# A change to a kernel

A Trainium2 kernel in raw Bass. Each change is traced through the code before it is run; then its result is given, and at the end why.

## The inputs

From the reference program:

~~~python
D_MODEL = 1024
BATCH = 1
SEQ = 128
DEPTH = 1
DEC_BATCH = 1
DEC_SEQ = 256
PAST_LEN = 128
GRID_W = 64
EPS = 1e-6
GLA_HEADS = 4
GLA_DK = 64
GLA_DV = 128
GLA_GATE_RANK = 16
GLA_GATE_NORM = 16.0
GLA_CHUNK = 32
GLA_KEY_W = GLA_HEADS * GLA_DK
GLA_VAL_W = GLA_HEADS * GLA_DV
MLA_HEADS = 4
Q_LORA = 256
KV_LORA = 128
NOPE_DIM = 64
ROPE_DIM = 32
V_DIM = 128
QK_DIM = NOPE_DIM + ROPE_DIM
MLA_OUT_W = MLA_HEADS * V_DIM
ROPE_THETA = 10000.0
ATTN_BLOCK = 128
MIX_W = GLA_VAL_W + MLA_OUT_W
IN_WIDTHS = (GLA_KEY_W, GLA_KEY_W, GLA_VAL_W, GLA_VAL_W, GLA_GATE_RANK, GLA_GATE_RANK, Q_LORA, KV_LORA, ROPE_DIM)
D_IN = sum(IN_WIDTHS)
N_EXPERTS = 64
TOP_K = 8
N_GROUPS = 8
TOPK_GROUPS = 4
D_EXPERT = 256
ROUTED_SCALE = 2.5
MOE_BLOCK = 128
kernel_name = 'hybrid_gla_mla_moe_diffusion_step'
~~~

The reference program's inputs, by name, type and shape:

~~~text
x_prompt: float32 [1, 128, 1024]
x_sample: float32 [1, 256, 1024]
c: float32 [1, 1024]
state_gla_fwd: float32 [1, 1, 4, 64, 128]
state_gla_bwd: float32 [1, 1, 4, 64, 128]
cache_mla_ckv: float32 [1, 1, 128, 128]
cache_mla_krope: float32 [1, 1, 128, 32]
c_ctx: float32 [1024]
w_ada: float32 [1, 1024, 6144]
b_ada: float32 [1, 6144]
g_norm1: float32 [1, 1024]
g_norm2: float32 [1, 1024]
w_in: float32 [1, 1024, 1984]
w_gk_fwd: float32 [1, 16, 256]
b_gk_fwd: float32 [1, 256]
w_gk_bwd: float32 [1, 16, 256]
b_gk_bwd: float32 [1, 256]
g_gla_out: float32 [1, 128]
g_q_lora: float32 [1, 256]
w_uq: float32 [1, 256, 384]
g_kv_lora: float32 [1, 128]
w_ukv: float32 [1, 128, 768]
g_qk_q: float32 [1, 96]
g_qk_k: float32 [1, 96]
w_out: float32 [1, 1024, 1024]
w_router: float32 [1, 1024, 64]
b_router: float32 [1, 64]
w_exp_gate: float32 [1, 64, 1024, 256]
w_exp_up: float32 [1, 64, 1024, 256]
w_exp_down: float32 [1, 64, 256, 1024]
w_sh_gate: float32 [1, 1024, 256]
w_sh_up: float32 [1, 1024, 256]
w_sh_down: float32 [1, 256, 1024]
~~~

## The kernel

This version passes the check below. Parts that the changes do not touch are left out, as marked.

~~~python
from contextlib import ExitStack
import numpy as np
import concourse.bass as bass
from concourse import mybir
F32 = mybir.dt.float32
F32R = mybir.dt.float32r
BF16 = mybir.dt.bfloat16
I32 = mybir.dt.int32
ALU = mybir.AluOpType
ACT = mybir.ActivationFunctionType
AX = mybir.AxisListType
P = 128
D = 1024
NC = D // P
NT = 3
TOK = NT * P
# ... lines 17 to 21 left out
NE, NG, TOPG, TOPK, DE = 64, 8, 4, 8, 256
# ... lines 23 to 26 left out
SLOT = 64
QTR = 32
QPU = P // QTR
PAIR = 2 * P
WIDE = 13
PINNED = (0, 1)
FREE = NE - len(PINNED)
NMAIN = NE // 2
NOVER = 56
NUNIT = NMAIN + NOVER // 2
UNITS = NUNIT + 2
NJOB = NE + NOVER
QMAIN, QOVER = NMAIN * QPU, 2 * NOVER
GCOL = 2 * QPU + 2
def shape_constants():
    i = np.arange(P)
    ident = np.eye(P, dtype=np.float32)
    before = (i[:, None] <= i[None, :]).astype(np.float32)
    after = (i[:, None] >= i[None, :]).astype(np.float32)
    strict = (i[:, None] < i[None, :]).astype(np.float32)
    half = ROPE // 4
# ... lines 48 to 56 left out
    earlier = np.broadcast_to((np.arange(NG)[None, :] < np.arange(NG)[:, None]).reshape(1, NG * NG), (P, NG * NG))
    over = np.broadcast_to(np.arange(NOVER).astype(np.float32), (P, NOVER))
    percol = np.arange(P)[:, None]
    last = 2 * NE * TOK
    key = -np.arange(NE).astype(np.float32)
    key[list(PINNED)] = -last * np.arange(1, len(PINNED) + 1)
    minus = np.broadcast_to(key, (P, NE))
    slots = np.where(np.isin(i, PINNED), SLOT + QTR, SLOT)[:, None]
    unit, quarter = np.arange(NMAIN)[:, None], np.arange(QPU)[None, :]
    wide = (unit > 0) & (unit <= WIDE)
    first = quarter < np.where(wide, 3, 2)
    ranks = np.where(first, unit - 1, FREE - unit)
    ranks[0] = np.where(first[0], FREE, FREE + 1)
    rankof = np.broadcast_to(ranks.reshape(1, -1), (P, QMAIN))
    turned = np.array([0, 2, 1, 0])[None, :]
    within = np.where(wide, turned, quarter % 2).reshape(1, -1)
    qoff = np.broadcast_to(QTR * np.concatenate([within, (np.arange(QOVER) % 2)[None]], 1), (P, QMAIN + QOVER))
    step = np.broadcast_to(SLOT * np.arange(TOK // SLOT), (P, TOK // SLOT))
    four = np.broadcast_to(4 * np.arange(NOVER // 4), (P, NOVER // 4))
# ... lines 76 to 95 stand in the diff
for _n, _w in (("g_gla_out", GDV), ("g_q_lora", QL), ("g_kv_lora", KL), ("g_qk_q", QK), ("g_qk_k", QK), ("b_router", NE)):
    RW[_n] = (_o, _w)
# ... lines 98 to 103 left out
def build(nc, A, O):
    ctx = ExitStack()
    with ctx:
        base = (nc.sbuf_base + 63) // 64 * 64
        def at(name, off, shape, dt=F32):
            return nc.alloc_sbuf_tensor_at(name, shape, dt, offset=base + int(off * KB))
        def sem(name):
            return ctx.enter_context(nc.semaphore(name))
# ... lines 112 to 160 left out
        ident, strict, ones = (keep[:, k * P:(k + 1) * P] for k in range(3))
# ... lines 162 to 172 left out
        def sm(*shape):
            n = int(np.prod(shape))
            a = small[:, small_used[0]:small_used[0] + n]
            small_used[0] += n
            if len(shape) == 2:
                a = a.rearrange("p (a b) -> p a b", b=shape[1])
            if len(shape) == 3:
                a = a.rearrange("p (a b c) -> p a b c", b=shape[1], c=shape[2])
            return a
# ... lines 182 to 205 left out
        ps = ctx.enter_context(nc.psum_tensor("ps", [P, 8, 512], F32))
# ... lines 207 to 212 left out
        S = {n: sem(n) for n in names}
# ... lines 214 to 218 left out
        xtmp = at("xtmp", 118, [P, D])
        w_router = at("w_router", 122, [P, NC, NE])
        x1 = at("x1", 46, [P, NT, D])
# ... lines 222 to 229 stand in the diff
        sh_a = [at(f"sh_a{t}", 58 + t, [P, DE]) for t in range(NT)]
        sh_aT = [at(f"sh_aT{t}", (201, 202, 123)[t], [P, 2, P]) for t in range(NT)]
        acc = at("acc", 34, [P, NT, D])
# ... lines 233 to 235 left out
        jobs = at("jobs", 9.5, [1, NJOB + 2], I32)
# ... lines 237 to 242 left out
        xs = at("xs", 62, [P, NC, PAIR])
# ... lines 244 to 247 left out
        first_pick = at("first_pick", 193, [P, NT, P], F32R)
# ... lines 249 to 255 left out
        def lc(n):
            return late[:, LCW[n][0]:LCW[n][0] + LCW[n][1]]
# ... lines 258 to 263 stand in the diff
            n = int(np.prod(shape))
            a = rt[:, rt_used[0]:rt_used[0] + n]
# ... lines 266 to 285 left out
        pcmp = rtile(NOVER // 4)
        slots = sm(4)
# ... lines 288 to 293 stand in the diff
        ss3, v3, r3, t3 = sm(NT), sm(NT), sm(NT), sm(NT)
# ... lines 295 to 302 stand in the diff
        gu_in = [sem(f"gu_in{k}") for k in range(2)]
        dn_in = [sem(f"dn_in{k}") for k in range(2)]
# ... lines 305 to 339 left out
        SPLIT = WIDE // 2 + 1
        AFTER = (5, SPLIT, 9)
# ... lines 342 to 348 left out
        def _(sp):
# ... lines 350 to 477 left out
            n_pairs = sp.value_load(jobs[0:1, NJOB:NJOB + 1], min_val=NMAIN // 2, max_val=NUNIT // 2)
# ... lines 479 to 487 left out
        def _(pe):
            def mm(out, l, r, first, last):
                return nc.tensor.matmul(out, l, r, start=first, stop=last)
# ... lines 491 to 569 left out
            first, second = range(NC // 2), range(NC // 2, NC)
# ... lines 571 to 786 left out
            def shared_up(t, cs=range(NC)):
                if cs[0] == 0:
                    pe.wait_ge(S["shgu_in"], 32)
                    pe.wait_ge(S["wo_sb"], wo_no[f"sg{t}"] - 2)
                o = wbank(f"sg{t}")
                for c in cs:
                    last = mm(o, h2T[:, c, t * P:(t + 1) * P], w_shgu[:, :, c, :], c == 0, c == NC - 1)
                if cs[-1] == NC - 1:
                    last.then_inc(S["wo_done"], 1)
# ... lines 796 to 801 left out
            def open_rest(n):
                if rest_no[n] > 3:
                    pe.wait_ge(S["rest_taken"], rest_no[n] - 3)
                return rbank(n)
            def shared_down(t):
                pe.wait_ge(S["shd_in"], 16)
                for n in range(2):
# ... lines 809 to 811 left out
                    last.then_inc(S["rest_done"], 1)
# ... lines 813 to 844 left out
            def gate_slots(first, bank=3):
                for k in range(first == 0, 2) if isinstance(first, int) else range(2):
                    for t in range(NT):
# ... lines 848 to 853 stand in the diff
            for t in range(NT):
                for b in range(t + 1):
# ... lines 856 to 863 left out
            mm(o[0:NE, NE:NE + 2], lc("minus")[0:1], ident[0:1, 0:2], False, True).then_inc(S["misc_done"], 1)
# ... lines 865 to 867 left out
            mm(o[0:1, 0:NE].rearrange("p (u j) -> p u j", j=2), lc("percol")[0:NE],
               ownm[0:NE].rearrange("e (u q) -> e u q", q=QPU)[:, :, 0::QPU - 1], True, True).then_inc(S["misc_done"], 1)
            pe.wait_ge(S["misc_sb"], freed_no["pos"])
            for n, z in (("tabP", posp), ("tabG", weight)):
                o = open_misc(n)
                if n == "tabG":
                    pe.wait_ge(S["weight_ready"], NT)
                for t in range(NT):
                    last = nc.tensor.transpose(o[0:NE, t * P:(t + 1) * P], z[:, t, :], ident)
                last.then_inc(S["misc_done"], 1)
            pe.wait_ge(S["first_pick"], 1)
# ... lines 879 to 885 stand in the diff
                o = open_misc(n)
# ... lines 887 to 892 left out
            shared_up(2, range(3, NC))
            pe.wait_ge(S["pick_ready"], 1)
# ... lines 895 to 900 stand in the diff
                mm(o[0:1, 0:NOVER], lc("percol")[0:NE], owner[0:NE], True, True)
                mm(o[0:1, NOVER:NOVER + 1], ntile[0:NE], ones[0:NE, 0:1], True, True).then_inc(S["rest_done"], 1)
                halves = owner[0:NE].unsqueeze(2).to_broadcast([NE, NOVER, 2])
# ... lines 904 to 908 left out
                last.then_inc(S["rest_done"], 1)
                o = open_rest("overK")
                for t in range(NT):
# ... lines 912 to 942 stand in the diff
            def down(p, half, wide):
                u = 2 * p + half
                pe.wait_ge(S["ast_ready"], u + 2)
# ... lines 946 to 952 left out
            def scatter(p, half, ks, rest_rows=0):
                i = 2 * p + half
                pe.wait_ge(S["place_ready"], i + 1)
                pe.wait_ge(S["yl_done"], 2 * i + 2)
# ... lines 957 to 968 stand in the diff
                                  ys[:, z, n * 512:(n + 1) * 512], z == 0, z == 1)
                    last.then_inc(S["scat_done"], 1)
            def scaled(k, unit, opens):
                n, t = last_order[k]
                h = slice(n * 512, (n + 1) * 512)
                if opens:
                    mm(ps[:, last_bank[k], :], place[:, unit, t * P:(t + 1) * P], yhigh[:, min(t, 1), h], True, False)
                    return mm(ps[:, last_bank[k], :], place[:, unit, t * P:(t + 1) * P], ylow[:, min(t, 1), h], False, False)
                return mm(ps[:, last_bank[k], :], place[:, unit, t * P:(t + 1) * P].bitcast(F32), yscaled[:, min(t, 1), h], False, True)
            pe.sem_inc(S["turned"], 1)
# ... lines 979 to 1045 stand in the diff
            final = pe.value_load(jobs[0:1, NJOB + 1:NJOB + 2], min_val=NMAIN // 2 - 1, max_val=NUNIT // 2 - 1)
            with pe.Fori(AFTER[2], final) as p:
                pair(p, False, AFTER_TILE[2])
# ... lines 1049 to 1064 stand in the diff
                down(p, 1, False)
                pe.wait_ge(S["place_ready"], 2 * p + 3)
# ... lines 1067 to 1070 left out
        def _(act):
            chain = [0]
            def own(i):
                chain[0] += 1
                i.then_inc(S["act_chain"], 1)
                act.wait_ge(S["act_chain"], chain[0])
# ... lines 1077 to 1082 left out
            def take(n, out, w=512, rowsn=P, scale=None):
                act.wait_ge(S["proj_done"], proj_no[n] + 1)
                i = pbank(n, w)[0:rowsn]
                if scale is None:
                    nc.scalar.copy(out, i).then_inc(S["proj_sb"], 1)
# ... lines 1088 to 1096 left out
            act.sem_inc(S["rn_ln"], 1)
            root(v1, t1, r1)
            for c in range(NC):
                act.wait_ge(S["xT_done"], c + 1)
                nc.scalar.copy(hT[:, c, :], ps[:, 4 + c % 4, 0:TOK]).then_inc(S["xT_sb"], 1)
            for t in range(NT):
                act.wait_ge(S["proj_done"], proj_no[f"mla{t}"] + 1)
                nc.scalar.copy(lrM[:, t], pbank(f"mla{t}")[:, 0:32].unsqueeze(1).to_broadcast([P, 4, 32])).then_inc(S["lr_sb"], 1)
                nc.scalar.copy(mla[:, t, :], pbank(f"mla{t}")[:, 32:448]).then_inc(S["proj_sb"], 1)
# ... lines 1106 to 1109 left out
            act.sem_inc(S["rn_ln"], 1)
# ... lines 1111 to 1139 left out
            act.sem_inc(S["proj_sb"], 1)
            def gla_copy(n, out):
                act.wait_ge(S["misc_done"], misc_no[n] + 1)
                nc.scalar.copy(out, mbank(n)).then_inc(S["misc_act"], 1)
            for t in (1, 2):
                if t == 2:
                    act.wait_ge(S["misc_done"], misc_no["p1T3"] + 1)
                for h in range(MH):
# ... lines 1148 to 1155 left out
                    act.sem_inc(S["proj_sb"], 1)
# ... lines 1157 to 1166 left out
            def norm2(t):
                if t == 2:
                    act.wait_ge(S["x1_half"], 1)
                    nc.scalar.activation(sq3[:, 0:512], x1[:, t, 0:512], ACT.Square, accum_out=ssa).then_inc(S["sq_half"], 1)
# ... lines 1171 to 1180 left out
            def scores_take(t):
# ... lines 1182 to 1184 left out
                act.sem_inc(S["hr_sb"], 1)
            def shared_silu(t):
# ... lines 1187 to 1189 left out
                nc.scalar.activation(sh_sil[:], wbank(f"sg{t}")[:, 0:DE], ACT.Silu).then_inc(S["sh_sil_ready"], 1)
            def shared_turned(t):
                act.wait_ge(S["hr_done"], hr_no[f"sa{t}"] + 1)
                nc.scalar.copy(sh_aT[t][:].rearrange("p f j -> p (f j)"), hbank(f"sa{t}", 2 * P)).then_inc(S["hr_sb"], 1)
# ... lines 1194 to 1202 left out
            act.wait_ge(S["h21_taken"], 1)
            act.sem_inc(S["hr_sb"], 1)
# ... lines 1205 to 1210 left out
            def silu(p, half):
                u = 2 * p + half
                act.wait_ge(S["up_done"], u + 1)
                act.wait_ge(S["gated"], u + 1)
                nc.scalar.activation(sil[:], ps[:, 0, 0:DE], ACT.Silu).then_inc(S["silu_done"], 1)
            def take_turned(p, half):
# ... lines 1217 to 1219 left out
                nc.scalar.copy(ast[:].rearrange("p f s -> p (f s)"), ps[:, 3, 0:2 * P]).then_inc(S["ast_ready"], 1)
            def high_y(p, half):
                u = 2 * p + half
                act.wait_ge(S["scat_done"], 6 * u + 6)
# ... lines 1224 to 1245 stand in the diff
                take_turned(p, 0)
# ... lines 1247 to 1255 stand in the diff
            act.wait_ge(S["tables_ready"], 1)
            n_pairs = act.value_load(jobs[0:1, NJOB:NJOB + 1], min_val=NMAIN // 2, max_val=NUNIT // 2)
            final = act.value_load(jobs[0:1, NJOB + 1:NJOB + 2], min_val=NMAIN // 2 - 1, max_val=NUNIT // 2 - 1)
            with act.Fori(SPLIT, final) as p:
                pair(p)
            with act.Fori(final, n_pairs) as p:
                for half in range(2):
                    silu(p, half)
                    take_turned(p, half)
                    if half == 0:
                        for k, (n, s) in enumerate(scale_order):
                            act.wait_ge(S["scaled_sb"], k + 1)
                            nc.scalar.copy(yhigh[:, s, n * 512:(n + 1) * 512], yscaled[:, s, n * 512:(n + 1) * 512]).then_inc(S["high_sb"], 1)
        @block.vector
        def _(dve):
            V = nc.vector
            chain = [0]
            def own(i):
                chain[0] += 1
                i.then_inc(S["dve_chain"], 1)
                dve.wait_ge(S["dve_chain"], chain[0])
# ... lines 1277 to 1302 left out
            V.memset(ps[:, 0, :], 0.0).then_inc(S["bank0_zero"], 1)
# ... lines 1304 to 1308 left out
            V.tensor_scalar(v1, ss1, 1.0 / D, EPS, ALU.mult, ALU.add).then_inc(S["rn_in"], 1)
# ... lines 1310 to 1313 left out
            for h in range(2):
                dve.wait_ge(S["ada1_used"], NC * (h + 1))
                V.tensor_copy(mod1[0:98, h], ps[0:98, 4 * h, 0:256]).then_inc(S["mod1_sb"], 1)
# ... lines 1317 to 1325 left out
                dve.sem_inc(S["mod_cols"], 1)
# ... lines 1327 to 1546 left out
                        V.tensor_tensor(h2[:, t, h], x1[:, t, h], mul2[s][:, h], ALU.mult).then_inc(S["xm_ready"], 1)
# ... lines 1548 to 1590 left out
                own(V.tensor_tensor(tie, tie, tc("earlier").unsqueeze(1).to_broadcast([P, n, NG * NG]), ALU.mult))
# ... lines 1592 to 1610 left out
            def weights(a, b):
# ... lines 1612 to 1617 left out
                V.scalar_tensor_tensor(weight[:, a:b], weight[:, a:b], SCALE_OUT,
                                       wsum[:, a:b].unsqueeze(2).to_broadcast([P, n, NE]), ALU.mult, ALU.mult).then_inc(S["weight_ready"], 1)
# ... lines 1620 to 1633 left out
            V.tensor_copy(h2T[:, 4:8, 2 * P:3 * P], hbank("h21").rearrange("p (c j) -> p c j", c=4)).then_inc(S["h21_taken"], 1)
# ... lines 1635 to 1638 left out
            def shared_act(t):
                dve.wait_ge(S["sh_sil_ready"], t + 1)
                V.tensor_tensor(sh_a[t][:], wbank(f"sg{t}")[:, DE:], sh_sil[:], ALU.mult).then_inc(S["wo_sb"], 1)
                dve.wait_ge(S["wo_sb"], wo_no[f"sg{t}"] + 1)
                dve.sem_inc(S["sh_a_ready"], 1)
# ... lines 1644 to 1650 left out
            V.tensor_scalar(ownm[0:NE], lc("rankof")[0:NE], rank[0:NE], None, ALU.is_equal).then_inc(S["ownm_ready"], 1)
# ... lines 1652 to 1655 left out
            dve.sem_inc(S["jobs_ready"], 1)
            off = lc("qoff").unsqueeze(1)
            dve.wait_ge(S["weight_ready"], NT)
# ... lines 1659 to 1667 left out
            V.tensor_tensor(first_pick[:].rearrange("p t (j s) -> p t j s", s=QTR),
                            slotrow[:, 0:P].rearrange("p (j s) -> p j s", s=QTR).unsqueeze(1).to_broadcast([P, NT, QPU, QTR]),
                            posq[:, :, 0:QPU].unsqueeze(3).to_broadcast([P, NT, QPU, QTR]), ALU.is_equal).then_inc(S["first_pick"], 1)
# ... lines 1671 to 1681 stand in the diff
            V.tensor_scalar(wide[0:NE], rank[0:NE], float(WIDE), float(QTR), ALU.is_lt, ALU.mult)
            own(V.tensor_scalar(narrow[0:NE], rank[0:NE], float(FREE - WIDE), float(QTR), ALU.is_ge, ALU.mult))
            own(V.scalar_tensor_tensor(cap[0:NE], wide[0:NE], lc("slots")[0:NE], narrow[0:NE], ALU.add, ALU.subtract))
            own(V.tensor_tensor(excess[0:NE], ncol[0:NE, 1:2], cap[0:NE], ALU.subtract))
            own(V.tensor_scalar(cmpc[0:NE], lc("step")[0:NE], excess[0:NE], None, ALU.is_lt))
# ... lines 1687 to 1699 left out
            def picks(p):
                cols_ = posq[:, :, bass.ds(p * 2 * QPU, 2 * QPU)] if not isinstance(p, int) else posq[:, :, p * 2 * QPU:(p + 1) * 2 * QPU]
                V.tensor_tensor(pick[:].rearrange("p t (j s) -> p t j s", s=QTR),
                                slotrow.rearrange("p (j s) -> p j s", s=QTR).unsqueeze(1).to_broadcast([P, NT, 2 * QPU, QTR]),
                                cols_.unsqueeze(3).to_broadcast([P, NT, 2 * QPU, QTR]), ALU.is_equal).then_inc(S["pick_ready"], 1)
# ... lines 1705 to 1711 stand in the diff
                V.tensor_reduce(next_slots[:, 2:4], gtmp, AX.X, ALU.add).then_inc(S["next_ready"], 1)
            dve.wait_ge(S["misc_sb"], freed_no["tabK"])
            V.tensor_tensor(pick[:, :, P:].rearrange("p t (j s) -> p t j s", s=QTR),
                            slotrow[:, P:].rearrange("p (j s) -> p j s", s=QTR).unsqueeze(1).to_broadcast([P, NT, QPU, QTR]),
# ... lines 1716 to 1726 stand in the diff
            dve.wait_ge(S["misc_sb"], freed_no["start"])
            ov = lc("over")[0:NE]
# ... lines 1729 to 1734 left out
            def take_slots(p):
                dve.wait_ge(S["next_ready"], p + 1)
                V.tensor_copy(slots, next_slots).then_inc(S["slots_done"], 1)
# ... lines 1738 to 1747 stand in the diff
                dve.wait_ge(S["turned"], u + 1)
                V.scalar_tensor_tensor(act_a[:], ps[:, 0, DE:2 * DE], gslot[:, half:half + 1], sil[:], ALU.mult, ALU.mult)\
# ... lines 1750 to 1760 stand in the diff
                for n in range(2):
                    dve.wait_ge(S["yh_done"], 2 * u + n + 1)
                    h = slice(n * 512, (n + 1) * 512)
                    V.tensor_tensor(ys[:, 1, h], ps[:, 1 + n, :], ys[:].bitcast(F32)[:, 0, h], ALU.subtract).then_inc(S["yl_done"], 1)
            def add_scattered(p, half):
                i = 2 * p + half
                for k in range(6):
                    dve.wait_ge(S["scat_done"], 6 * i + k + 1)
                    a = acc[:, k // 2, k % 2 * 512:(k % 2 + 1) * 512]
                    V.tensor_tensor(a, a, ps[:, 4 + (6 * half + k) % 4, :], ALU.add).then_inc(S["acc_done"], 1)
            picks(1)
            tokens(0, 1)
# ... lines 1773 to 1789 stand in the diff
                u = 2 * p + half
                dve.wait_ge(S["scat_done"], 6 * u + 6)
                for n in range(2):
                    dve.wait_ge(S["y_done"], 2 * u + n + 3)
                    h = slice(n * 512, (n + 1) * 512)
                    for s in (1, 0):
                        last = V.tensor_tensor(yscaled[:, s, h], ps[:, 1 + n, :], gt2[:, s, h], ALU.mult)
                        if half == 0:
                            last.then_inc(S["scaled_sb"], 1)
                    if half == 0:
                        dve.wait_ge(S["scaled_sb"], 2 * n + 2)
                        dve.sem_inc(S["yl_done"], 1)
                    else:
                        last.then_inc(S["yl_done"], 1)
                if half == 0:
                    for k, (n, s) in enumerate(scale_order):
                        h = slice(n * 512, (n + 1) * 512)
                        dve.wait_ge(S["high_sb"], k + 1)
                        V.tensor_tensor(ylow[:, s, h], yscaled[:, s, h], yhigh[:].bitcast(F32)[:, s, h], ALU.subtract).then_inc(S["low_sb"], 1)
            def residual(t):
# ... lines 1810 to 1827 stand in the diff
                pair(p)
            def take_rest(n):
                dve.wait_ge(S["rest_done"], rest_no[n] + 1)
                return rbank(n)
            def taken(i):
                i.then_inc(S["rest_taken"], 1)
            i = take_rest("overR")
            own(V.tensor_copy(jobs[0:1, NE:NJOB], i[0:1, 0:NOVER]))
            taken(V.tensor_scalar(pcmp[0:1], lc("four")[0:1], i[0:1, NOVER:NOVER + 1], None, ALU.is_lt))
            dve.wait_ge(S["rest_taken"], 1)
# ... lines 1838 to 1842 left out
            taken(V.scalar_tensor_tensor(posq[:, :, QMAIN:QMAIN + QOVER], i[:, 0:NT * QOVER].rearrange("p (t j) -> p t j", t=NT), -1.0,
                                         off[:, :, QMAIN:].to_broadcast([P, NT, QOVER]), ALU.add, ALU.subtract))
            V.memset(gmov[:, :, NUNIT:, :].bitcast(F32), 0.0)
            taken(gates(take_rest("overK"), NMAIN, NUNIT))
# ... lines 1847 to 1853 stand in the diff
            add_shared(0)
            for t in range(1, NT):
                with dve.Fori(AFTER[t - 1], AFTER[t]) as p:
                    pair(p)
                add_shared(t)
            n_pairs = dve.value_load(jobs[0:1, NJOB:NJOB + 1], min_val=NMAIN // 2, max_val=NUNIT // 2)
            final = dve.value_load(jobs[0:1, NJOB + 1:NJOB + 2], min_val=NMAIN // 2 - 1, max_val=NUNIT // 2 - 1)
            with dve.Fori(AFTER[2], final) as p:
                pair(p)
            with dve.Fori(final, n_pairs) as p:
                gated(p, 0)
# ... lines 1865 to 1871 stand in the diff
                gated(p, 1)
                residual(2)
                scaled_y(p, 1)
                dve.wait_ge(S["z_ready"], NT)
                for k, (n, t) in enumerate(last_order):
                    dve.wait_ge(S["scat_done"], 12 * p + 13 + k)
                    h = slice(n * 512, (n + 1) * 512)
                    V.tensor_tensor(x1[:, t, h], x1[:, t, h], ps[:, last_bank[k], :], ALU.add).then_inc(S["y_ready"], 1)
        @block.gpsimd
        def _(pool):
            G = nc.gpsimd
            pool.wait_ge(S["ada1_used"], 2 * NC)
            G.memset(modrow[:], 0.0).then_inc(S["modrow_zero"], 1)
# ... lines 1885 to 1894 left out
            pool.sem_inc(S["krope_ready"], 1)
            pool.wait_ge(S["qe_ready"], 1)
            G.memset(stateP[:], 0.0).then_inc(S["zero_ready"], 1)
# ... lines 1898 to 1904 left out
            for t in range(NT):
                pool.wait_ge(S["misc_sb"], freed_no[f"A{t}1"])
# ... lines 1907 to 1939 stand in the diff
          "g_norm2", "w_in", "w_uq", "w_ukv", "w_out", "w_router", "w_exp_down", "w_sh_gate",
          "w_sh_up", "w_sh_down")
def kernel(**inputs):
# ... lines 1943 to 1947 left out
    arrays = {n: a[n] for n in _WHOLE}
# ... lines 1949 to 1954 left out
                                                          "b_router")])[None]
    gates = _np.zeros((2, 2, 32, P), _np.float32)
# ... lines 1957 to 1964 stand in the diff
    arrays["c_late"] = _np.ascontiguousarray(_np.concatenate([part(n) for n in LATE], 1))
    arrays["c_trunk"] = _np.ascontiguousarray(_np.concatenate([part(n) for n in CW if n not in KEEP + LATE], 1))
# ... lines 1967 to 1973 left out
~~~

## The check

Each version is built for the chip and then run in the instruction-level simulator with its race detector on. The run must end, and the outputs must be finite and agree with the reference within bounds. A version can fail by a data race, a semaphore race, a deadlock, NaN or inf, wrong values, a read of memory that it has not written, or a refusal by the build. The simulator fills memory that was never written with NaN and refuses most reads of bytes that still belong to an earlier tile. The race detector takes semaphore waits and drains, with what follows from them, as order. Queue order serves between TensorE's matmuls and transposes, except in the row-tile case below; on another engine it does not order a compute instruction's write after an earlier compute instruction's read, whatever the distance. It also counts as data races, when nothing orders them, two engines on one PSUM bank and 32-partition quadrant, reads included; two matmuls from different row tiles of one tiling mode into one bank and quadrant; and two Pool instructions in which different Q7 cores both read or both write the same 16 partitions, the cores being counted from each operand's start partition. A wait on an engine's compute instruction covers its earlier compute instructions. Most reads of SBUF or PSUM bytes last written under another tensor's name are refused, padding included.

## Change 1, to the kernel above

~~~diff
--- before.py
+++ after.py
@@ -76,20 +76,22 @@
     token = np.broadcast_to((TOK - np.arange(TOK)).astype(np.float32), (P, TOK))
     mine = (i[:, None] // QTR == (np.arange(2 * QPU) % QPU)[None, :]).astype(np.float32)
     number = TOK - i[:, None] - P * np.arange(NT)[None, :]
+    fan = (i[:, None] % QTR == i[None, :] % QTR).astype(np.float32)
+    piece = (QPU * TOK + i // QTR)[:, None]
     return np.ascontiguousarray(np.concatenate(
         [ident, before, after, strict, c, s, slot, earlier, np.ones((P, P)), token, mine, number,
-         over, percol, minus, rankof, qoff, step, four, slots], 1).astype(np.float32))
+         over, percol, minus, rankof, qoff, step, four, slots, fan, piece], 1).astype(np.float32))
 CW = {}
 _o = 0
 for _n, _w in (("ident", P), ("before", P), ("after", P), ("strict", P), ("cos", 2 * ROPE), ("sin", 2 * ROPE),
                ("slot", PAIR), ("earlier", NG * NG), ("ones", P), ("token", TOK), ("mine", 2 * QPU), ("number", NT),
                ("over", NOVER), ("percol", 1), ("minus", NE), ("rankof", QMAIN), ("qoff", QMAIN + QOVER),
-               ("step", TOK // SLOT), ("four", NOVER // 4), ("slots", 1)):
+               ("step", TOK // SLOT), ("four", NOVER // 4), ("slots", 1), ("fan", P), ("piece", 1)):
     CW[_n] = (_o, _w)
     _o += _w
 CONST_W = _o
 KEEP = ("ident", "strict", "ones", "slot")
-LATE = ("token", "mine", "number", "over", "percol", "minus", "rankof", "qoff", "step", "four", "slots")
+LATE = ("token", "mine", "number", "over", "percol", "minus", "rankof", "qoff", "step", "four", "slots", "fan", "piece")
 KEEP_W, LATE_W = (sum(CW[_n][1] for _n in _k) for _k in (KEEP, LATE))
 RW = {}
 _o = 0
@@ -222,8 +224,8 @@
         sq3 = at("sq3", 186, [P, D])
         h2 = at("h2", 34, [P, NT, D])
         h2T = at("h2T", 62, [P, NC, TOK])
-        xg = at("xg", 10, [P, 2, D])
-        slot_row = at("slot_row", 9, [P, 2], I32)
+        xg = at("xg", 10, [P, 2, QPU, D // QPU])
+        piece_row = at("piece_row", 9, [P, 2, QPU], I32)
         w_shgu = at("w_shgu", 94, [P, 2, NC, DE])
         w_shd = at("w_shd", 174, [P, 2, D])
         sh_sil = at("sh_sil", 61, [P, DE])
@@ -258,6 +260,7 @@
         token, mine, number = lc("token"), lc("mine"), lc("number")
         gt2 = at("gt2", 18, [P, 2, D])
         h2_dram = nc.dram_tensor("h2_spill", [TOK, D], F32, kind="Internal").ap()
+        h2_pieces = h2_dram.rearrange("t (g d) -> (t g) d", g=QPU)
         mod_dram = nc.dram_tensor("mod_spill", [4, 2, D], F32, kind="Internal").ap()
         rt_used = [0]
         def rtile(*shape):
@@ -288,6 +291,7 @@
         gtok, gslot = slots[:, 0:2], slots[:, 2:4]
         next_slots = sm(4)
         gtmp = sm(2, 2 * QPU)
+        fanned = sm(2, QPU)
         maskb = rtb[:, 0:3 * NE].rearrange("p (t e) -> p t e", e=NE)
         strictb, onesb = rtb[:, 3 * NE:3 * NE + P], rtb[:, 3 * NE + P:3 * NE + 2 * P]
         slotsb, countb = rtb[:, 3 * NE + 2 * P:4 * NE + 2 * P], rtb[:, 4 * NE + 2 * P:]
@@ -295,8 +299,8 @@
         ssa, va = sm(1), sm(1)
         names2 = ("x1_in w_router_in shgu_in shd_in late_in x1_ready sq_done h2_ready "
                  "score_ready mask_ready cnt_sb ownm_ready owner_ready jobs_ready tables_ready sh_sil_ready sh_a_ready "
-                 "begun weight_ready h21_taken x1_half sq_half xm_ready h2_out row_ready row_taken xt_done next_ready rest_done rest_taken gt2_in scaled_sb high_sb low_sb z_ready y_ready y_out "
-                 "first_pick first_gates first_row pick_ready gtmp_ready xs_act xs_dve gates_done slots_done place_ready up_done silu_done gated "
+                 "begun weight_ready h21_taken x1_half sq_half xm_ready h2_out row_ready next_ready rest_done rest_taken gt2_in scaled_sb high_sb low_sb z_ready y_ready y_out "
+                 "first_pick first_gates first_row pick_ready gtmp_ready xs_ready fan_ready fan_done gates_done slots_done place_ready up_done silu_done gated "
                  "turned ast_ready y_done yh_done yl_done scat_done acc_done").split()
         S.update({n: sem(n) for n in names2})
         xg_in = [sem(f"xg_in{k}") for k in range(2)]
@@ -848,6 +852,11 @@
                         g = gmov[:, t, first + k, :] if isinstance(first, int) else gmov[:, t, bass.ds(first + k, 1), :].rearrange("p a b -> p (a b)")
                         last = mm(ps[:, bank, PAIR + k * GCOL:PAIR + (k + 1) * GCOL], pick[:, t, k * P:(k + 1) * P], g, t == 0, t == NT - 1)
                 last.then_inc(S["gates_done"], 1)
+            def fan_out(k, halves, bank=3):
+                pe.wait_ge(S["fan_ready"], k + 1)
+                a, b = halves[0] * QPU, (halves[-1] + 1) * QPU
+                o = ps[:, bank, PAIR + 2 * GCOL:PAIR + 2 * GCOL + 2 * QPU]
+                mm(o[:, a:b], lc("fan"), fanned.rearrange("p k q -> p (k q)")[:, a:b], True, True).then_inc(S["fan_done"], 1)
             pe.wait_ge(S["mask_ready"], 1)
             pe.wait_ge(S["late_in"], 16)
             o = open_misc("pos")
@@ -879,7 +888,9 @@
             for t in range(NT):
                 last = mm(ps[:, 1, PAIR:PAIR + GCOL], first_pick[:, t, :], gmov[:, t, 0, :], t == 0, t == NT - 1)
             last.then_inc(S["first_gates"], 1)
-            shared_up(2, range(3))
+            shared_up(2, range(1))
+            fan_out(0, range(1), 1)
+            shared_up(2, range(1, 3))
             shared_turn(0)
             pe.wait_ge(S["misc_sb"], freed_no["tabG"])
             for n, z in (("tabJ", poT), ("tabK", gaT)):
@@ -895,6 +906,7 @@
             pe.wait_ge(S["hr_sb"], hr_no["sa0"] + 1)
             gate_slots(0, 1)
             shared_turn(1)
+            fan_out(1, range(1, 2), 1)
             def over_tables():
                 pe.wait_ge(S["owner_ready"], 1)
                 o = open_rest("overR")
@@ -912,31 +924,24 @@
                     w = o[:, t * QOVER:(t + 1) * QOVER].rearrange("p (j h) -> p j h", h=2)
                     last = mm(w, gaT[0:NE, t, :], halves, True, True)
                 last.then_inc(S["rest_done"], 1)
-            def tokens_t(half, n, first=False):
-                bank = 2 if first and n else 4 + 2 * half + n
-                for c in range(4):
-                    last = nc.tensor.transpose(ps[:, bank, c * P:(c + 1) * P], xg[:, half, 4 * n + c::NC], ident)
-                last.then_inc(S["xt_done"], 1)
             def columns(wide):
                 return ((0, 32, 0), (32, 64, 0), (64, 96, 0 if wide else 1), (96, P, 1))
             def up(p, half, wide):
                 u = 2 * p + half
                 pe.wait_ge(gu_in[half], 32 * p + 32)
                 pe.wait_ge(S["gated"], u + 1)
+                pe.wait_ge(S["xs_ready"], u + 1)
                 for c in range(NC):
-                    if c == 0:
-                        pe.wait_ge(S["xs_act"], 2 * p + half + 1)
-                    if c == 4:
-                        pe.wait_ge(S["xs_dve"], 2 * p + half + 1)
                     for a, b, j in columns(wide):
                         last = mm(ps[a:b, 0, :], xs[:, c, half * P + a:half * P + b], raw_gu[half][j][:, c, :], c == 0, c == NC - 1)
                 last.then_inc(S["up_done"], 1)
-            def turn(p, half, more):
+            def turn(p, half, slots_of):
                 u = 2 * p + half
                 pe.wait_ge(S["gated"], u + 2)
                 pe.wait_ge(S["ast_ready"], u + 1)
-                if more:
-                    pe.wait_ge(S["next_ready"], p + 2)
+                if slots_of is not None:
+                    pe.wait_ge(S["next_ready"], slots_of + 2)
+                    pe.wait_ge(S["row_ready"], slots_of + 2)
                 for f in range(2):
                     last = nc.tensor.transpose(ps[:, 3, f * P:(f + 1) * P], act_a[:, f::2], ident)
                 last.then_inc(S["turned"], 1)
@@ -957,12 +962,7 @@
                 if rest_rows:
                     pe.wait_ge(S["rest_taken"], rest_rows)
                 for k in ks:
-                    if half or k > 3:
-                        pe.wait_ge(S["acc_done"], 6 * i + k - 3)
-                    elif k == 2:
-                        pe.wait_ge(S["xs_act"], 2 * p + 2)
-                    elif k == 3:
-                        pe.wait_ge(S["xs_dve"], 2 * p + 2)
+                    pe.wait_ge(S["acc_done"], 6 * i + k)
                     t, n = k // 2, k % 2
                     for z in range(2):
                         last = mm(ps[:, 4 + (6 * half + k) % 4, :], place[:, 1 - half, t * P:(t + 1) * P],
@@ -979,67 +979,55 @@
             pe.sem_inc(S["y_done"], 2)
             pe.sem_inc(S["scat_done"], 6)
             pe.wait_ge(S["wo_sb"], wo_no["sg1"] + 1)
-            pe.wait_ge(xg_in[0], 16)
-            for n in range(2):
-                tokens_t(0, n, True)
             pe.wait_ge(S["hr_sb"], hr_no["sa1"] + 1)
             up(0, 0, False)
             pe.wait_ge(S["next_ready"], 1)
             shared_turn(2)
-            turn(0, 0, False)
+            turn(0, 0, None)
             pe.wait_ge(S["misc_sb"], freed_all)
-            pe.wait_ge(xg_in[1], 16)
-            for n in range(2):
-                tokens_t(1, n)
             pe.wait_ge(S["pick_ready"], 2)
             pe.wait_ge(S["ast_ready"], 2)
             gate_slots(2)
             pe.wait_ge(S["hr_sb"], len(hr))
             down(0, 0, False)
+            fan_out(2, range(2))
             up(0, 1, True)
             scatter(0, 1, range(3))
-            turn(0, 1, True)
+            turn(0, 1, 0)
             scatter(0, 1, range(3, 6))
-            for half in range(2):
-                pe.wait_ge(xg_in[half], 32)
-                for n in range(2):
-                    pe.wait_ge(S["acc_done"], 9 + 2 * half + n)
-                    tokens_t(half, n)
+            pe.wait_ge(S["pick_ready"], 3)
+            pe.wait_ge(S["ast_ready"], 3)
+            gate_slots(4)
             down(0, 1, True)
             def pair(p, wide, rest_rows=0):
-                pe.wait_ge(S["pick_ready"], p + 2)
-                pe.wait_ge(S["ast_ready"], 2 * p + 1)
-                gate_slots(2 * p + 2)
+                fan_out(p + 2, range(2))
                 up(p, 0, wide)
                 scatter(p, 0, range(3), rest_rows)
-                turn(p, 0, True)
+                turn(p, 0, p)
                 scatter(p, 0, range(3, 6))
                 down(p, 0, wide)
                 up(p, 1, wide)
                 scatter(p, 1, range(3))
-                turn(p, 1, False)
+                turn(p, 1, None)
                 scatter(p, 1, range(3, 6))
-                for half in range(2):
-                    pe.wait_ge(xg_in[half], 16 * p + 32)
-                    for n in range(2):
-                        pe.wait_ge(S["acc_done"], 12 * p + 9 + 2 * half + n)
-                        tokens_t(half, n)
+                pe.wait_ge(S["pick_ready"], p + 3)
+                pe.wait_ge(S["ast_ready"], 2 * p + 3)
+                gate_slots(2 * p + 4)
                 down(p, 1, wide)
-            def tokens_copied(p):
-                pe.wait_ge(S["xs_act"], 2 * p + 2)
-                pe.wait_ge(S["xs_dve"], 2 * p + 2)
+            def scatters_added(p):
+                pe.wait_ge(S["acc_done"], 12 * p + 3)
             with pe.Fori(1, AFTER[0]) as p:
                 pair(p, True)
-            tokens_copied(AFTER[0])
+            scatters_added(AFTER[0])
             over_tables()
             shared_down(0)
             with pe.Fori(AFTER[0], AFTER[1]) as p:
                 pair(p, True, AFTER_TILE[0])
-            tokens_copied(AFTER[1])
+            scatters_added(AFTER[1])
             shared_down(1)
             with pe.Fori(AFTER[1], AFTER[2]) as p:
                 pair(p, False, AFTER_TILE[1])
-            tokens_copied(AFTER[2])
+            scatters_added(AFTER[2])
             shared_down(2)
             pe.wait_ge(S["tables_ready"], 1)
             n_pairs = pe.value_load(jobs[0:1, NJOB:NJOB + 1], min_val=NMAIN // 2, max_val=NUNIT // 2)
@@ -1049,16 +1037,16 @@
             with pe.Fori(final, n_pairs) as p:
                 up(p, 0, False)
                 scatter(p, 0, range(3))
-                turn(p, 0, False)
+                turn(p, 0, None)
                 scatter(p, 0, range(3, 6))
                 down(p, 0, False)
                 up(p, 1, False)
                 pe.wait_ge(S["place_ready"], 2 * p + 2)
                 pe.wait_ge(S["low_sb"], 4)
-                pe.wait_ge(S["acc_done"], 12 * p + 6)
+                pe.wait_ge(S["acc_done"], 12 * p + 9)
                 for k in range(4):
                     scaled(k, 0, True).then_inc(S["scat_done"], 1)
-                turn(p, 1, False)
+                turn(p, 1, None)
                 scaled(4, 0, True).then_inc(S["scat_done"], 1)
                 pe.wait_ge(S["ast_ready"], 2 * p + 3)
                 scaled(5, 0, True).then_inc(S["scat_done"], 1)
@@ -1224,22 +1212,13 @@
                 for n in range(2):
                     act.wait_ge(S["y_done"], 2 * u + n + 3)
                     nc.scalar.copy(ys[:, 0, n * 512:(n + 1) * 512], ps[:, 1 + n, :]).then_inc(S["yh_done"], 1)
-            def tokens(p, half):
-                act.wait_ge(S["xt_done"], 4 * p + 2 * half + 1)
-                nc.scalar.copy(xs[:, 0:4, half * P:(half + 1) * P], ps[:, 4 + 2 * half, :].rearrange("p (c s) -> p c s", c=4))\
-                    .then_inc(S["xs_act"], 1)
             act.sem_inc(S["ast_ready"], 1)
-            tokens(0, 0)
             silu(0, 0)
             shared_turned(2)
             take_turned(0, 0)
-            tokens(0, 1)
             high_y(0, 0)
             silu(0, 1)
             take_turned(0, 1)
-            act.wait_ge(S["up_done"], 2)
-            tokens(1, 0)
-            tokens(1, 1)
             high_y(0, 1)
             def pair(p):
                 silu(p, 0)
@@ -1247,9 +1226,6 @@
                 high_y(p, 0)
                 silu(p, 1)
                 take_turned(p, 1)
-                act.wait_ge(S["up_done"], 2 * p + 2)
-                tokens(p + 1, 0)
-                tokens(p + 1, 1)
                 high_y(p, 1)
             with act.Fori(1, SPLIT) as p:
                 pair(p)
@@ -1671,11 +1647,17 @@
             i = take("tabP")
             freed(V.tensor_copy(poT[0:NE].rearrange("p t j -> p (t j)"), i[0:NE, 0:TOK]))
             dve.wait_ge(S["first_gates"], 1)
+            def piece_rows(k, halves, s, bank=3):
+                dve.wait_ge(S["fan_done"], k + 1)
+                a, b = halves[0], halves[-1] + 1
+                o = ps[:, bank, PAIR + 2 * GCOL:PAIR + 2 * GCOL + 2 * QPU].rearrange("p (k q) -> p k q", k=2)
+                V.tensor_scalar(piece_row[:, a:b], o[:, a:b], -float(QPU), lc("piece"), ALU.mult, ALU.add).then_inc(S[s], 1)
             o = ps[:, 1, PAIR:PAIR + GCOL]
-            V.tensor_scalar(slot_row[:, 0:1], o[:, 2 * QPU:2 * QPU + 1], -1.0, float(TOK), ALU.mult, ALU.add).then_inc(S["first_row"], 1)
+            V.tensor_scalar(fanned[:, 0], mine[:, 0:QPU], o[:, 2 * QPU:2 * QPU + 1], None, ALU.mult).then_inc(S["fan_ready"], 1)
             V.tensor_copy(next_slots[:, 0:1], o[:, 2 * QPU:2 * QPU + 1])
             own(V.tensor_tensor(gtmp[:, 0, :], o[:, 0:2 * QPU], mine, ALU.mult))
             V.tensor_reduce(next_slots[:, 2:3], gtmp[:, 0, :], AX.X, ALU.add)
+            piece_rows(0, range(1), "first_row", 1)
             i = take("tabG")
             freed(V.tensor_copy(gaT[0:NE].rearrange("p t j -> p (t j)"), i[0:NE, 0:TOK]))
             shared_act(0)
@@ -1705,7 +1687,8 @@
             def gate_slots(p, bank=3):
                 dve.wait_ge(S["gates_done"], p + 1)
                 o = ps[:, bank, PAIR:PAIR + 2 * GCOL].rearrange("p (k g) -> p k g", k=2)
-                V.tensor_scalar(slot_row[:].unsqueeze(2), o[:, :, 2 * QPU:2 * QPU + 1], -1.0, float(TOK), ALU.mult, ALU.add).then_inc(S["row_ready"], 1)
+                V.tensor_tensor(fanned, mine[:, 0:QPU].unsqueeze(1).to_broadcast([P, 2, QPU]),
+                                o[:, :, 2 * QPU:2 * QPU + 1].to_broadcast([P, 2, QPU]), ALU.mult).then_inc(S["fan_ready"], 1)
                 V.tensor_copy(next_slots[:, 0:2].unsqueeze(2), o[:, :, 2 * QPU:2 * QPU + 1])
                 V.tensor_tensor(gtmp, o[:, :, 0:2 * QPU], mine.unsqueeze(1).to_broadcast([P, 2, 2 * QPU]), ALU.mult).then_inc(S["gtmp_ready"], 1)
                 dve.wait_ge(S["gtmp_ready"], p + 1)
@@ -1716,11 +1699,12 @@
                             posq[:, :, QPU:2 * QPU].unsqueeze(3).to_broadcast([P, NT, QPU, QTR]), ALU.is_equal).then_inc(S["pick_ready"], 1)
             dve.wait_ge(S["gates_done"], 1)
             o = ps[:, 1, PAIR + GCOL:PAIR + 2 * GCOL]
-            V.tensor_scalar(slot_row[:, 1:2], o[:, 2 * QPU:2 * QPU + 1], -1.0, float(TOK), ALU.mult, ALU.add).then_inc(S["row_ready"], 1)
+            V.tensor_scalar(fanned[:, 1], mine[:, 0:QPU], o[:, 2 * QPU:2 * QPU + 1], None, ALU.mult).then_inc(S["fan_ready"], 1)
             V.tensor_copy(next_slots[:, 1:2], o[:, 2 * QPU:2 * QPU + 1])
             V.tensor_tensor(gtmp[:, 1, :], o[:, 0:2 * QPU], mine, ALU.mult).then_inc(S["gtmp_ready"], 1)
             dve.wait_ge(S["gtmp_ready"], 1)
             V.tensor_reduce(next_slots[:, 3:4], gtmp[:, 1, :], AX.X, ALU.add).then_inc(S["next_ready"], 1)
+            piece_rows(1, range(1, 2), "row_ready", 1)
             shared_act(2)
             i = take("start")
             freed(V.tensor_copy(base[0:NE], i[0:NE, 0:1]))
@@ -1738,10 +1722,12 @@
                 dve.wait_ge(S["slots_done"], p + 1)
             def places(k):
                 V.tensor_scalar(place[:, k, :], token, gtok[:, k:k + 1], None, ALU.is_equal).then_inc(S["place_ready"], 1)
-            def tokens(p, half, bank=None):
-                dve.wait_ge(S["xt_done"], 4 * p + 2 * half + 2)
-                V.tensor_copy(xs[:, 4:8, half * P:(half + 1) * P], ps[:, bank or 5 + 2 * half, :].rearrange("p (c s) -> p c s", c=4))\
-                    .then_inc(S["xs_dve"], 1)
+            def tokens(p, half):
+                dve.wait_ge(xg_in[half], 16 * QPU * (p + 1))
+                if not isinstance(p, int) or p:
+                    dve.wait_ge(S["up_done"], 2 * p - 1 + half)
+                V.transpose(xs[:, :, half * P:(half + 1) * P].rearrange("p c (q s) -> p q c s", s=QTR),
+                            xg[:, half].rearrange("p q (c j) -> p q c j", j=QTR)).then_inc(S["xs_ready"], 1)
             def gated(p, half):
                 u = 2 * p + half
                 dve.wait_ge(S["silu_done"], u + 1)
@@ -1750,11 +1736,11 @@
                     .then_inc(S["gated"], 1)
             dve.sem_inc(S["gated"], 1)
             take_slots(0)
-            tokens(0, 0, 2)
+            tokens(0, 0)
             dve.sem_inc(S["place_ready"], 1)
             places(0)
             dve.sem_inc(S["yl_done"], 2)
-            dve.sem_inc(S["acc_done"], 6)
+            dve.sem_inc(S["acc_done"], 9)
             gated(0, 0)
             def low_y(p, half):
                 u = 2 * p + half
@@ -1773,17 +1759,18 @@
             gate_slots(1)
             picks(2)
             places(1)
+            piece_rows(2, range(2), "row_ready")
             low_y(0, 0)
+            tokens(1, 0)
             gated(0, 1)
             dve.wait_ge(S["hr_sb"], len(hr))
             dve.wait_ge(S["h2_out"], 16 * NT)
             for k in range(6):
                 dve.wait_ge(S["scat_done"], 6 + k + 1)
                 V.tensor_copy(acc[:, k // 2, k % 2 * 512:(k % 2 + 1) * 512], ps[:, 4 + (6 + k) % 4, :]).then_inc(S["acc_done"], 1)
-            dve.wait_ge(S["up_done"], 2)
-            tokens(1, 0)
             tokens(1, 1)
             take_slots(1)
+            gate_slots(2)
             places(0)
             low_y(0, 1)
             def scaled_y(p, half):
@@ -1810,18 +1797,18 @@
                 own(V.tensor_tensor(acc[:, t], acc[:, t], gt2[:, min(t, 1)], ALU.mult))
                 V.tensor_tensor(x1[:, t], x1[:, t], acc[:, t], ALU.add).then_inc(S["z_ready"], 1)
             def pair(p):
-                gate_slots(p + 1)
+                piece_rows(p + 2, range(2), "row_ready")
                 picks(p + 2)
                 gated(p, 0)
                 add_scattered(p, 0)
                 places(1)
                 low_y(p, 0)
+                tokens(p + 1, 0)
                 gated(p, 1)
                 add_scattered(p, 1)
-                dve.wait_ge(S["up_done"], 2 * p + 2)
-                tokens(p + 1, 0)
                 tokens(p + 1, 1)
                 take_slots(p + 1)
+                gate_slots(p + 2)
                 places(0)
                 low_y(p, 1)
             with dve.Fori(1, AFTER[0]) as p:
@@ -1847,7 +1834,7 @@
             dve.wait_ge(S["rest_taken"], 3)
             dve.sem_inc(S["tables_ready"], 1)
             def add_shared(t):
-                dve.wait_ge(S["acc_done"], 12 * AFTER[t])
+                dve.wait_ge(S["acc_done"], 12 * AFTER[t] + 3)
                 for n in range(2):
                     a = acc[:, t, n * 512:(n + 1) * 512]
                     taken(V.tensor_tensor(a, a, take_rest(f"sd{t}{n}"), ALU.add))
@@ -1865,7 +1852,7 @@
                 add_scattered(p, 0)
                 places(1)
                 dve.wait_ge(S["gt2_in"], 32)
-                dve.wait_ge(S["acc_done"], 12 * p + 6)
+                dve.wait_ge(S["acc_done"], 12 * p + 9)
                 residual(0)
                 scaled_y(p, 0)
                 residual(1)
@@ -1907,33 +1894,30 @@
                 G.tensor_tensor(attn[:, :, :, 0], attn[:, :, :, 0], attn[:, :, :, 1], ALU.add).then_inc(S["attn_ready"], 1)
             pool.wait_ge(S["g2_act"], 1)
             gain(2)
+            def fetch(half):
+                for q in range(QPU):
+                    G.indirect_dma_start(xg[:, half, q], None, h2_pieces, bass.IndirectOffsetOnAxis(ap=piece_row[:, half, q:q + 1], axis=0),
+                                         bounds_check=QPU * TOK - 1, oob_is_err=False).then_inc(xg_in[half], 16)
             def gather(p):
+                pool.wait_ge(S["xs_ready"], 2 * p)
                 pool.wait_ge(S["row_ready"], p + 1)
-                pool.sem_inc(S["row_taken"], 1)
                 for half in range(2):
-                    G.indirect_dma_start(xg[:, half], None, h2_dram, bass.IndirectOffsetOnAxis(ap=slot_row[:, half:half + 1], axis=0),
-                                         bounds_check=TOK - 1, oob_is_err=False)\
-                        .then_inc(xg_in[half], 16)
+                    fetch(half)
             pool.wait_ge(S["h2_ready"], 1)
             G.memset(xg[:], 0.0).then_inc(S["pool_chain"], 1)
             pool.wait_ge(S["pool_chain"], NT + 5)
             pool.wait_ge(S["h2_out"], 16 * NT)
             pool.wait_ge(S["first_row"], 1)
-            G.indirect_dma_start(xg[:, 0], None, h2_dram, bass.IndirectOffsetOnAxis(ap=slot_row[:, 0:1], axis=0),
-                                 bounds_check=TOK - 1, oob_is_err=False).then_inc(xg_in[0], 16)
+            fetch(0)
             pool.sem_inc(S["begun"], 1)
             pool.wait_ge(S["row_ready"], 1)
-            pool.sem_inc(S["row_taken"], 1)
-            G.indirect_dma_start(xg[:, 1], None, h2_dram, bass.IndirectOffsetOnAxis(ap=slot_row[:, 1:2], axis=0),
-                                 bounds_check=TOK - 1, oob_is_err=False).then_inc(xg_in[1], 16)
-            with pool.Fori(0, SPLIT) as p:
-                pool.wait_ge(S["xt_done"], 4 * p + 4)
-                gather(p + 1)
+            fetch(1)
+            with pool.Fori(1, SPLIT) as p:
+                gather(p)
             pool.wait_ge(S["tables_ready"], 1)
-            final = pool.value_load(jobs[0:1, NJOB + 1:NJOB + 2], min_val=NMAIN // 2 - 1, max_val=NUNIT // 2 - 1)
-            with pool.Fori(SPLIT, final) as p:
-                pool.wait_ge(S["xt_done"], 4 * p + 4)
-                gather(p + 1)
+            n_pairs = pool.value_load(jobs[0:1, NJOB:NJOB + 1], min_val=NMAIN // 2, max_val=NUNIT // 2)
+            with pool.Fori(SPLIT, n_pairs) as p:
+                gather(p)
 _OUTS = [("y_prompt", (1, P, D)), ("y_sample", (1, 2 * P, D)), ("new_fwd", (1, 1, GH, GDK, GDV)),
          ("new_bwd", (1, 1, GH, GDK, GDV)), ("new_ckv", (1, 1, P, KL)), ("new_krope", (1, 1, P, ROPE))]
 _WHOLE = ("x_prompt", "x_sample", "state_gla_fwd", "state_gla_bwd", "cache_mla_ckv", "cache_mla_krope", "w_ada", "b_ada",
@@ -1957,8 +1941,8 @@
     gates[0, :, 0:16] = a["w_gk_fwd"][0].reshape(16, 2, P).transpose(1, 0, 2)
     gates[1, :, 16:32] = a["w_gk_bwd"][0].reshape(16, 2, P).transpose(1, 0, 2)
     arrays["c_wgk"] = gates.reshape(P, P)
-    halves = [a[n][0].reshape(NE, P, NC, 1, DE) for n in ("w_exp_gate", "w_exp_up")]
-    arrays["c_gate_up"] = _np.concatenate(halves, 3).reshape(NE, P, 2 * NC * DE)
+    halves = [a[n][0].reshape(NE, QPU, NC, QTR, DE).transpose(0, 1, 3, 2, 4)[:, :, :, :, None] for n in ("w_exp_gate", "w_exp_up")]
+    arrays["c_gate_up"] = _np.concatenate(halves, 4).reshape(NE, P, 2 * NC * DE)
     const = shape_constants()
     part = lambda n: const[:, CW[n][0]:CW[n][0] + CW[n][1]]
     arrays["c_keep"] = _np.ascontiguousarray(_np.concatenate([part(n) for n in KEEP], 1))
~~~

### Trace

1. Hunks in order.
- Constants: `fan` (128 columns) and `piece` (1) join `CW` and `LATE`.
- Buffers: `xg` becomes `[P, 2, QPU, 256]` at 10, `piece_row` replaces `slot_row` at 9, and `h2_pieces` views the spill as 1536 rows of 256. `fanned = sm(2, QPU)` is new.
- Semaphores: `xs_ready`, `fan_ready`, `fan_done` replace `xs_act`, `xs_dve`, `xt_done`, `row_taken`.
- PE: `fan_out` writes `ps` bank 1 or 3, columns 276 to 283. `tokens_t` goes. `up`, `turn`, `scatter` get new waits. `gate_slots` moves to the end of a pair.
- ACT: `tokens` goes.
- DVE: `piece_rows`, a new `fanned` write in three places, and `tokens` as `V.transpose` into `xs`. `acc_done` starts at 9.
- Pool: four piece gathers per half.
- Host: `c_gate_up` is reordered.

2. Row arithmetic. `fan[i, m]` is one when i and m agree mod 32. `fanned[i, k, q]` keeps the gathered number only where i // 32 == q. So the product at partition m, column q is the number v of slot 32q + m % 32. `piece_row` becomes `-4v + 1536 + m // 32`, which is 4(384 - v) + m // 32, the wanted piece of token 384 - v. An empty slot gives 1536 or more, beyond `bounds_check=QPU * TOK - 1`, and `xg` was set to zero at the start. The indices are right.

3. Layout. `xg[32g + r, half, q, 32c + j]` holds feature 256g + 32c + j of slot 32q + r. A transpose of 32×32 blocks puts it at partition 32g + j, and the output pattern places it at `xs[32g + j, c, half*P + 32q + r]`. The host reshape `(NE, QPU, NC, QTR, DE)` with transpose `(0,1,3,2,4)` puts feature 256g + 32c + j at partition 32g + j, chunk c. They match. The operands have three free dims and sit in SBUF. The Trainium skill gives the DVE transpose as independent 32×32 blocks, which is what is needed.

4. Space. `xg` is still 8192 bytes, from 10 to 18, where `gt2` begins. `piece_row` takes 32 bytes below `jobs` at 9.5. Late constants go from 905 to 1034 floats, 3620 to 4136 bytes. The line placing `late` is left out, as is the size of `small`, so neither is judged.

5. Does `tokens(0, 0)` overwrite `h2T` (also at 62) while PE still reads it? DVE runs `shared_act(2)` first, which waits for `sh_sil_ready` 3. ACT's shared silu reads the finished `sg2` bank, so the last `shared_up(2)` matmul is done. Closed.

6. Gather and transpose counts. Half 0 of the first pair: four DMAs of 16 give 64, the value `16 * QPU * 1` awaits. `gather(1)` waits for `xs_ready` 2, so both halves of `xg` have been read. `tokens(1, 0)` waits for `xg_in[0]` 128 and `up_done` 1; `tokens(1, 1)` waits for `up_done` 2. A middle trip p=4 awaits 320 in `tokens(4, 0)`, which is five fetches. `piece_rows(p + 2)` overwrites `piece_row` only after `tokens(p, 1)` has seen all DMAs that read it. The Pool loop ends with `gather(n_pairs - 1)`, and the last full pair `final - 1` makes the tokens for it. Closed.

7. `acc_done`. Scatter number n = 6i + k reuses the bank of n - 4. With 9 preset and the first real add at n = 6, that bank's add gives 9 + (n - 4 - 6) + 1 = n, exactly the wait `6 * i + k`. After pair p - 1 the count is 12p + 3, as `scatters_added` and `add_shared` expect. Closed.

8. Progress of the first pair. PE `fan_out(2, range(2))` precedes `up(0, 1)`. DVE `gate_slots(1)` needs `gates_done` 2, issued before `down(0, 0)`. `piece_rows(2)` then needs `fan_done` 3, and `turn(0, 1, 0)` needs `next_ready` 2 and `row_ready` 2, both from those DVE calls. No cycle appears in the printed lines.

9. Bank 1 around the first fan. PE ends the first gates with `last.then_inc(S["first_gates"], 1)`. DVE then issues, with `o = ps[:, 1, PAIR:PAIR + GCOL]`:
- `V.tensor_scalar(fanned[:, 0], ..., o[:, 2 * QPU:2 * QPU + 1], ...).then_inc(S["fan_ready"], 1)`
- `V.tensor_copy(next_slots[:, 0:1], o[:, 2 * QPU:2 * QPU + 1])`
- `own(V.tensor_tensor(gtmp[:, 0, :], o[:, 0:2 * QPU], mine, ALU.mult))`

The increment sits on the first of three reads of bank 1. `fan_ready` 1 says nothing about the copy and the product after it. PE waits `pe.wait_ge(S["fan_ready"], k + 1)` with k=0 and then writes `ps[:, 1, 276:280]` on all 128 partitions.

10. Does something else order that write after the two reads? Between `first_gates` and `fan_out(0, range(1), 1)` PE runs only `shared_up(2, range(1))`. Its waits are `shgu_in` 32 and `wo_sb` at `wo_no["sg2"] - 2`. A wait on `shared_act(0)`'s increment could not help: DVE runs that after `piece_rows(0, ...)`, which itself waits for `fan_done` 1. DVE has no increment between the first read and that wait except `own`'s `dve_chain`, which no printed PE line waits on, and `fan_out` itself waits only on `fan_ready`. In the other direction the DVE reads do not wait for `fan_done`; that wait comes after them. So the copy and the product are unordered with the matmul. Columns differ (264 and 256 to 263 against 276 to 279), but bank and quadrants are the same. The Trainium skill's PSUM page says a different address in the same bank and quadrant still collides, so disjoint columns are no defence.

11. The pattern repeats. For k=1 DVE increments `fan_ready` on the `fanned[:, 1]` write and then reads bank 1 twice more, while `fan_out(1, range(1, 2), 1)` waits only for `fan_ready` 2 after `shared_turn(1)`. In `gate_slots(p)` the first `tensor_tensor` increments `fan_ready`, then the `next_slots` copy and the `gtmp` product read bank 3. `fan_out(2, range(2))` and, in most trips, `fan_out(p + 2, range(2))` write bank 3 behind `fan_ready` alone. The `next_ready` wait in `turn`, which would cover these reads, comes later in PE order.

12. Other users of bank 3. ACT's `take_turned` read is covered by `ast_ready` in `down` or before `gate_slots`. The read in `piece_rows` is covered by `row_ready` in `turn`, and later gate matmuls follow that. `fanned` is rewritten only after `fan_done`. These close.

13. Weighing. Indices, layout, gather counts and scatter counts hold. The fault met first is the bank 1 pair at the first fan: PE's matmul against DVE's `next_slots` copy and `gtmp` product, with no order in either direction on any schedule. The bank 3 cases follow in later pairs. The unseen `late` placement leaves a smaller doubt. The forecast is a data race by PSUM bank conflict.

Verdict before the run: it fails with a data race (chance of passing: 9 in 100).

### Result

The version failed with a data race.

~~~text
PsumBankConflict: PSUM bank conflict (core 0): PE WRITE(ps) and the earlier DVE READ(ps) both use PSUM bank 1, partitions 0-31, and nothing orders them: the earlier instruction is DVE instruction #379 and engine PE is only synchronized with DVE instructions through #377.
Prior Instruction I-4208 : DVE TensorTensor out=[dt.float32@small_50_set+398:[[600, 128], [1, 8]]] in=[dt.float32@ps_set+768:[[4096, 128], [1, 8]], dt.float32@late_130_set+384:[[1034, 128], [1, 8]]] op=AluOpType.mult  update:S[dve_chain]++1
Current Instruction I-1541 :  PE Matmult wait:S[fan_ready]>=1 out=[dt.float32@ps_set+788:[[4096, 128], [1, 4]]] in=[dt.float32@small_50_set+414:[[600, 128], [1, 4]], dt.float32@late_130_set+905:[[1034, 128], [1, 128]]] start_tensor_calc=True stop_tensor_calc=True tile_size=(128, 128) tile_position=(0, 0)  update:S[fan_done]++1
~~~

## Trying a fix

Steps 9 and 10 found it: DVE #379 is the `gtmp[:, 0, :]` product (bank 1, columns 256 to 263), the PE matmult is `fan_out(0, range(1), 1)` (column 276), and `S[fan_ready]>=1` covers DVE only through #377, the `fanned[:, 0]` write. Step 11's two repeats are mended likewise.

~~~diff
--- before.py
+++ after.py
@@ -1654,7 +1654,7 @@
                 V.tensor_scalar(piece_row[:, a:b], o[:, a:b], -float(QPU), lc("piece"), ALU.mult, ALU.add).then_inc(S[s], 1)
             o = ps[:, 1, PAIR:PAIR + GCOL]
-            V.tensor_scalar(fanned[:, 0], mine[:, 0:QPU], o[:, 2 * QPU:2 * QPU + 1], None, ALU.mult).then_inc(S["fan_ready"], 1)
             V.tensor_copy(next_slots[:, 0:1], o[:, 2 * QPU:2 * QPU + 1])
             own(V.tensor_tensor(gtmp[:, 0, :], o[:, 0:2 * QPU], mine, ALU.mult))
+            V.tensor_scalar(fanned[:, 0], mine[:, 0:QPU], o[:, 2 * QPU:2 * QPU + 1], None, ALU.mult).then_inc(S["fan_ready"], 1)
             V.tensor_reduce(next_slots[:, 2:3], gtmp[:, 0, :], AX.X, ALU.add)
             piece_rows(0, range(1), "first_row", 1)
@@ -1688,8 +1688,8 @@
                 dve.wait_ge(S["gates_done"], p + 1)
                 o = ps[:, bank, PAIR:PAIR + 2 * GCOL].rearrange("p (k g) -> p k g", k=2)
+                V.tensor_copy(next_slots[:, 0:2].unsqueeze(2), o[:, :, 2 * QPU:2 * QPU + 1])
+                V.tensor_tensor(gtmp, o[:, :, 0:2 * QPU], mine.unsqueeze(1).to_broadcast([P, 2, 2 * QPU]), ALU.mult).then_inc(S["gtmp_ready"], 1)
                 V.tensor_tensor(fanned, mine[:, 0:QPU].unsqueeze(1).to_broadcast([P, 2, QPU]),
                                 o[:, :, 2 * QPU:2 * QPU + 1].to_broadcast([P, 2, QPU]), ALU.mult).then_inc(S["fan_ready"], 1)
-                V.tensor_copy(next_slots[:, 0:2].unsqueeze(2), o[:, :, 2 * QPU:2 * QPU + 1])
-                V.tensor_tensor(gtmp, o[:, :, 0:2 * QPU], mine.unsqueeze(1).to_broadcast([P, 2, 2 * QPU]), ALU.mult).then_inc(S["gtmp_ready"], 1)
                 dve.wait_ge(S["gtmp_ready"], p + 1)
                 V.tensor_reduce(next_slots[:, 2:4], gtmp, AX.X, ALU.add).then_inc(S["next_ready"], 1)
@@ -1700,7 +1700,7 @@
             dve.wait_ge(S["gates_done"], 1)
             o = ps[:, 1, PAIR + GCOL:PAIR + 2 * GCOL]
-            V.tensor_scalar(fanned[:, 1], mine[:, 0:QPU], o[:, 2 * QPU:2 * QPU + 1], None, ALU.mult).then_inc(S["fan_ready"], 1)
             V.tensor_copy(next_slots[:, 1:2], o[:, 2 * QPU:2 * QPU + 1])
             V.tensor_tensor(gtmp[:, 1, :], o[:, 0:2 * QPU], mine, ALU.mult).then_inc(S["gtmp_ready"], 1)
+            V.tensor_scalar(fanned[:, 1], mine[:, 0:QPU], o[:, 2 * QPU:2 * QPU + 1], None, ALU.mult).then_inc(S["fan_ready"], 1)
             dve.wait_ge(S["gtmp_ready"], 1)
             V.tensor_reduce(next_slots[:, 3:4], gtmp[:, 1, :], AX.X, ALU.add).then_inc(S["next_ready"], 1)
~~~

At all three places `fanned` becomes the last DVE read of the gates bank, so its `fan_ready` increment covers the copy and the product before `fan_out` writes. No count, buffer or wait changes, and `fan_done` is still awaited only later, so no cycle arises. The remaining risk is a fault that the stop hid: the four-dimensional `V.transpose`, the piece gathers, or a bank shared with a left-out line. The printed counts close, which favours a pass. Chance of passing: 72 in 100.

The patched version passed the check.

The run confirms that with `fan_ready` on the third gate read the check finds no conflict and the values agree; the patched version was not run on a chip. It cures the fault: each fan matmul now follows the copy and the product. `fanned` is the last read of the bank only up to `fan_out`: `piece_rows` reads the same bank afterwards, behind `fan_done`. It gives up only the overlap of `fan_out` with those reads, which was the fault. All three places were patched at once, so the bank 3 and half 1 hunks are not proven needed by a run of their own.

## Why change 1 failed

The rule comes from the check and the PSUM page of the Trainium skill: two engines may not use one bank and 32-partition quadrant without an order, whatever the columns.

The kernel before the change had no fan matmul. Its next printed write to bank 1 there, `gate_slots(0, 1)`, stood behind `pick_ready` 1, incremented after these reads.

A chip is at risk too: the skill page gives `PSUM_COLLISION` and wrong read data when such accesses overlap. That overlap was not run.

The trace in hindsight. The forecast was right. Steps 9 and 10 decided it, naming the product and the copy against the first fan matmul. In step 6, `tokens(4, 0)` is issued in DVE's trip p=3, not p=4; its count of 320 stands. The late width of 1034 floats in step 4 is confirmed by the message. Step 11's further pairs are likely, not run: `shared_turn(1)` and part of `down` are left out, so another wait could cover some. The patched version has none of them. Its pass agrees with the closings of steps 5 to 8 and 12. Since the patch only moves three DVE instructions and changes no address, the pass also removes the doubt over the unseen `late` placement, as far as the check can see it.

To carry over. When a new matmul writes a PSUM bank that DVE is still reading, check that some wait orders it after the last of those reads. An increment on that read or on a later DVE compute instruction serves; one on an earlier read, even the one that produces its operand, does not. Separate columns do not help.
